# Hybrid recurrent and windowed-attention layer with a top-4 mixture of experts

A Trainium2 kernel in raw Bass, and a series of changes to it. Each change is traced through the code, then its result is given.

The kernel normalises and projects 520 token rows, runs a gated recurrent mixer beside windowed attention, adds the output projection, and then applies a top-4 mixture of 32 experts. Weights pass through `ring`, twelve SBUF slots that SP fills and the tensor engine reads; `pieces_used` counts the slots it has finished with. In the expert phase GpSimd gathers rows into `xg` and scatters results from `yrow`, the tensor engine transposes and multiplies, VectorE builds slot lists and adds biases, and ScalarE applies the sigmoid and writes `yrow`. Each engine runs its own instruction stream, with runtime loops over passes and over experts or expert pairs. Explicit semaphore waits, many with register values, are what orders the engines and DMAs.

## The inputs

The reference program's inputs, by name, type and shape:

~~~text
x_prompt: float32 [1, 512, 1024]
x_sample: float32 [8, 1, 1024]
state_C: float32 [1, 8, 4, 64, 128]
state_n: float32 [1, 8, 4, 64]
state_m: float32 [1, 8, 4]
cache_k: float32 [1, 8, 128, 2, 64]
cache_v: float32 [1, 8, 128, 2, 64]
rel_bias: float32 [32, 8]
norm1: float32 [1, 1024]
w_in: float32 [1, 1024, 2312]
b_if: float32 [1, 8]
m_gain: float32 [1, 512]
sinks: float32 [1, 8]
w_out: float32 [1, 1024, 1024]
norm2: float32 [1, 1024]
w_router: float32 [1, 1024, 32]
b_router: float32 [1, 32]
w_gate: float32 [1, 32, 1024, 1024]
b_gate: float32 [1, 32, 1024]
w_up: float32 [1, 32, 1024, 1024]
b_up: float32 [1, 32, 1024]
w_down: float32 [1, 32, 1024, 1024]
b_down: float32 [1, 32, 1024]
final_norm: float32 [1024]
~~~

## The kernel

This version passes the check below. Parts that the changes do not touch are left out, as marked.

~~~python
from contextlib import ExitStack
import concourse.bass as bass
from concourse import mybir
F32 = mybir.dt.float32
I32 = mybir.dt.int32
U32 = mybir.dt.uint32
ALU = mybir.AluOpType
ACT = mybir.ActivationFunctionType
AX_X = mybir.AxisListType.X
P = 128
D = 1024
KC = D // P
T = 512
NB = 8
TT = T + NB
NT = T // P
NTILE = NT + 1
HALF = TT // 2
MH, DK, DV = 4, 64, 128
AH, KV, HD = 8, 2, 64
GRP = AH // KV
WIN = 128
NE, TOPK = 32, 4
FB = D // P
CAP = 96
PASSES = -(-TT // CAP)
RING = 12
PIECE = 2048
N_IN = 9
N_OUT = 4
N_FIRST = N_IN + N_OUT
EPS = 1e-5
LIMIT, ALPHA = 7.0, 1.702
NEG = -1e30
RLEN = 383
NBUCKET, MAXDIST = 32, 128
BIG = 1.0e6
ROWS = TT * TOPK
ZQ, ZK, ZV, ZO, ZAQ, ZAK, ZAV, NZ = 0, 2, 4, 8, 12, 16, 17, 18
def rows(i):
    return P if i < NT else NB
def count_passes(most):
    return (most + (CAP - 1)) // CAP
def alone(eng, sem, value):
    value = eng.to_reg(value)
    eng.wait_ge(sem, 1)
    eng.wait_ge(sem, value)
def bucket_starts():
    half = NBUCKET // 2
    ratio = (MAXDIST / half) ** (1.0 / (NBUCKET - half))
    starts = list(range(half))
    for b in range(NBUCKET - half):
        edge = half * ratio ** b
        starts.append(half if b == 0 else int(edge) + 1)
    return starts + [MAXDIST + 1]
def hybrid_step(nc, a, o):
    with ExitStack() as ctx:
        def sb(name, shape, dt=F32):
            return ctx.enter_context(nc.sbuf_tensor(name, shape, dt))
        def sem(name):
            return ctx.enter_context(nc.semaphore(name))
        ring = sb("ring", [P, RING, PIECE])
        reg_a = sb("reg_a", [P, KC * TT])
        reg_z = sb("reg_z", [P, NZ * TT])
        reg_x = sb("reg_x", [P, 2048])
        reg_t = sb("reg_t", [P, 4120])
        reg_b = sb("reg_b", [P, 2048])
        reg_w = sb("reg_w", [P, 2048])
        reg_p = sb("reg_p", [P, 1536])
        reg_c = sb("reg_c", [P, 2304])
        xnT = reg_a[:, :].rearrange("p (c t) -> p c t", c=KC)
        mixT = xnT
# ... lines 73 to 106 left out
        bias = reg_b[:, :].rearrange("p (h k) -> p h k", h=AH)
        xhat = reg_b[:, :].rearrange("p (b n) -> p b n", b=2)
        wexp = reg_w[:, 0:1024].rearrange("p (b n) -> p b n", b=2)
        neg_m = reg_w[:, 1024:1536]
# ... lines 111 to 128 left out
        eU = reg_c[:, 1536:2304].rearrange("p (c n) -> p c n", c=KC)
        y_all = ring[:, 0:10, :].rearrange("p (i s) n -> p i (s n)", s=2)
        gates = sb("gates", [8, TT])
        ident = sb("ident", [P, P])
        ones = reg_t[:, 2560:2688]
        tri = reg_t[:, 2688:2816]
        cols = sb("cols", [P, 20])
        small = sb("small", [P, 96])
        ssq, rstd = small[:, 0:8], small[:, 8:16]
        sink_bc = small[:, 16:24]
# ... lines 139 to 141 left out
        b_if = small[0:8, 88:89]
        eps_col = small[:, 89:90]
        gsc = sb("gsc", [P, 24])
        d_in = reg_t[:, 400:464]
        q16, k16, n16, kw16 = d_in[:, 0:16], d_in[:, 16:32], d_in[:, 32:48], d_in[:, 48:64]
        part = reg_t[:, 0:132]
        part2 = part[:, 0:130]
        vrep = reg_t[:, 132:264]
        dl = reg_t[0:64, 264:400]
        ds = sb("ds", [64, 24])
        wif_v = reg_p[:, 960:1024].rearrange("p (c n) -> p c n", c=KC)
        idx8 = sb("idx8", [P, 8], U32)
        slot_tok = sb("slot_tok", [P, 2], U32)
        slot_dst = sb("slot_dst", [P, 2], U32)
        slot_gate = sb("slot_gate", [P, 2])
        slot_tmp = sb("slot_tmp", [P, 2])
        count_i = sb("count_i", [1, 1], I32)
        r32 = reg_w[0:32, 0:136]
        d32 = reg_w[0:32, 136:160]
        h_state = [reg_x[0:DK, h * (DV + 1):(h + 1) * (DV + 1)] for h in range(MH)]
        ak_last = reg_p[:, 1024:1152]
        junk = reg_c[:, 0:D]
        h32 = reg_w[0:32, 160:288]
        s32 = reg_w[0:32, 288:416]
        q64 = reg_w[0:64, 416:480]
        q2 = reg_w[0:64, 480:608]
        kv16 = reg_w[0:16, 608:736]
        kvown = reg_w[0:64, 736:864]
        qbd = reg_w[:, 864:928]
        sT = reg_w[:, 928:992]
        pT = reg_w[:, 992:1056]
        oT = reg_w[:, 1056:1120]
# ... lines 174 to 181 left out
        kvm = reg_w[0:64, 1710:1712]
        kvi = sb("kvi", [64, 2], I32)
        negsel = reg_p[0:4, 432:944]
        ps = [ctx.enter_context(nc.psum_tensor(f"ps{n}", [P, 512], F32)) for n in range(8)]
        def dram(name, shape):
            return nc.dram_tensor(name, shape, F32).ap()
# ... lines 188 to 191 left out
        sc_mix = dram("sc_mix", (2, NB, 512))
        xhat_rows = dram("xhat_rows", (TT, D))
        moe_rows = dram("moe_rows", (ROWS, D))
        piece_in = [sem(f"piece_in_{s}") for s in range(RING)]
        pieces_used = sem("pieces_used")
        x_in = [sem("x_in_0"), sem("x_in_1")]
        consts_in, relT_in, cache_in = sem("consts_in"), sem("relT_in"), sem("cache_in")
# ... lines 199 to 218 left out
        otok_ready, oT_psum, mixa_ready = sem("otok_ready"), sem("oT_psum"), sem("mixa_ready")
        sample_dve, sample_act, sample_pe = sem("sample_dve"), sem("sample_act"), sem("sample_pe")
        (dabs_ready, q2_ready, dpart_ready, dm_ready, dstate_ready, dss_ready, dh_ready, qbd_ready, dlogit_ready,
         datt_ready) = ((sample_dve, n + 1) for n in range(10))
        dln_ready, dw_ready, vrep_ready, sT_ready, dprob_ready, dpT_ready, doT_ready = (
            (sample_act, n + 1) for n in range(7))
        rep_psum, dsum_psum, own_psum, srow_psum, dpT_psum, do_psum, orow_psum = (
            (sample_pe, n + 1) for n in range(7))
        drms_ready = sem("drms_ready")
        zs_psum, zs_ready, zs_out, dec_in = sem("zs_psum"), sem("zs_ready"), sem("zs_out"), sem("dec_in")
        dstate_out = sem("dstate_out")
        kc_psum, kc_ready, ks_psum = sem("kc_psum"), sem("kc_ready"), sem("ks_psum")
        mixs_out, mixs_in, mixs_psum, mixs_ready = sem("mixs_out"), sem("mixs_in"), sem("mixs_psum"), sem("mixs_ready")
        xr_in = [sem("xr_in_0"), sem("xr_in_1")]
        y_psum, y_ready, rms2_ready = sem("y_psum"), sem("y_ready"), sem("rms2_ready")
        xhat_ready, xhat_out = sem("xhat_ready"), [sem("xhat_out_0"), sem("xhat_out_1")]
        x2_psum, x2_ready = sem("x2_psum"), sem("x2_ready")
        lg_psum, top_ready, gexp_ready = sem("lg_psum"), sem("top_ready"), sem("gexp_ready")
        sel_ready, rank_psum, count_ready = sem("sel_ready"), sem("rank_psum"), sem("count_ready")
        late_in, bias_rows_in, eb_psum, eb_ready = sem("late_in"), sem("bias_rows_in"), sem("eb_psum"), sem("eb_ready")
        onehot_ready, list_psum, slots_ready = sem("onehot_ready"), sem("list_psum"), sem("slots_ready")
        rows_in = [sem("rows_in_0"), sem("rows_in_1")]
        ex_psum, ex_ready = sem("ex_psum"), sem("ex_ready")
        g_ready, sg_ready = sem("g_ready"), sem("sg_ready")
        h_ready, yT_ready = sem("h_ready"), sem("yT_ready")
        yt_psum, yrow_ready = sem("yt_psum"), sem("yrow_ready")
        rows_out = [sem("rows_out_0"), sem("rows_out_1")]
        last_in = [sem(f"last_in_{i}") for i in range(NTILE)]
        pair_ready, fsum_ready = sem("pair_ready"), sem("fsum_ready")
        frms_ready, fin_ready, fin_out = sem("frms_ready"), sem("fin_ready"), sem("fin_out")
        w_in = a["w_in"][0].rearrange("(c p) n -> p c n", p=P)
        w_out = a["w_out"][0].rearrange("(c p) n -> p c n", p=P)
        x_p, x_s = a["x_prompt"][0], a["x_sample"].rearrange("b t d -> (b t) d")
        cut = [0, 256, 512, 768, 1024, 1280, 1544, 1800, 2056]
        GATE_COL = 1536
        def x_rows(i):
            return x_p[i * P:(i + 1) * P, :] if i < NT else x_s
        def landed(k):
            return piece_in[k % RING], 16 * (k // RING + 1)
        def piece(k):
            return ring[:, k % RING, :]
        CONSTS = 6
        DEC_IN = 12
        block = ctx.enter_context(nc.Block())
        @block.sync
        def _(sp):
            def load_first(k):
                if k >= RING:
                    sp.wait_ge(pieces_used, k - RING + 1)
                if k < N_IN:
                    dst = piece(k).rearrange("p (c n) -> p c n", c=KC)
                    src = w_in[:, :, cut[k]:cut[k] + 256]
                else:
                    c = 2 * (k - N_IN)
                    dst = piece(k).rearrange("p (c n) -> p c n", c=2)
                    src = w_out[:, c:c + 2, :]
                sp.dma_start(dst, src).then_inc(landed(k)[0], 16)
            for i in range(NTILE):
                if i >= 2:
                    sp.wait_ge(xT_psum, 2 * (i - 1))
                    sp.wait_ge(rms_ready, i - 1)
                sp.dma_start(xbuf[0:rows(i), i % 2, :], x_rows(i)).then_inc(x_in[i % 2], 16)
                if i == 1:
                    for k in range(4):
                        load_first(k)
            for k in range(4, N_FIRST):
                load_first(k)
            def load_experts(base):
                with sp.Fori(0, NE) as e:
                    used = sp.snap(e * RING + base * RING)
                    for k in range(RING):
                        m, c = k // 4, 2 * (k % 4)
                        w = a[("w_gate", "w_up", "w_down")[m]][0].rearrange("e (c p) n -> p e c n", p=P)
                        alone(sp, pieces_used, used + k + 2)
                        slot = (N_FIRST + k) % RING
                        sp.dma_start(ring[:, slot, :].rearrange("p (c n) -> p c n", c=2),
                                     w[:, bass.ds(e, 1), c:c + 2, :].rearrange("p e c n -> p (e c) n")
                                     ).then_inc(piece_in[slot], 16)
            load_experts(0)
            sp.wait_ge(count_ready, 1)
            most = sp.value_load(count_i[0:1, 0:1], min_val=0, max_val=TT)
            turns = sp.snap(count_passes(most) * NE)
            all_used, out_0, out_1 = sp.snap(turns * RING + N_FIRST), sp.snap(turns * 8), sp.snap(turns * 8 + 16)
            with sp.Fori(1, PASSES) as again:
                with sp.If(again * CAP < most):
                    load_experts(again * NE)
            alone(sp, pieces_used, all_used)
            alone(sp, rows_out[0], out_0)
            alone(sp, rows_out[1], out_1)
            for i in range(NTILE):
                src = moe_rows[i * P * TOPK:(i * P + rows(i)) * TOPK, :].rearrange("(p k) n -> p (k n)", k=TOPK)
                sp.dma_start(y_all[0:rows(i), i, :], src).then_inc(last_in[i], 16)
        @block.gpsimd
        def _(pool):
            pool.memset(ident[:, :], 0.0)
            pool.drain()
            pool.affine_select(ident[:, :], ident[:, :], [[-1, P]], ALU.not_equal, 1.0, base=0,
                               channel_multiplier=1).then_inc(ident_made, 1)
            pool.memset(negsel[:, :], 0.0)
            pool.memset(v_tok[:, :, :, DV:DV + 1], 1.0)
            pool.memset(bias_rows, NEG)
            pool.drain()
            neg_v = negsel[:, :].rearrange("p (h n) -> p h n", h=MH)
            pool.affine_select(neg_v, neg_v, [[1, MH], [0, P]], ALU.not_equal, -1.0, base=0, channel_multiplier=-1)
# ... lines 323 to 338 left out
            pool.iota(kvi[:, 0:1], [[0, 1]], base=0, channel_multiplier=1)
            pool.memset(slot_dst[:, :].bitcast(I32), 2 * ROWS)
            pool.memset(slot_gate[:, :], 0.0)
            pool.drain()
# ... lines 343 to 366 left out
                      allow_small_or_imprecise_dtypes=True)
            pool.drain()
            pool.engine_nop().then_inc(iotas_made, 1)
            def gather(u, t1):
                alone(pool, slots_ready, t1)
                pool.indirect_dma_start(
                    xg[0:CAP, u, :], None, xhat_rows[:, :],
                    bass.IndirectOffsetOnAxis(slot_tok[0:CAP, u:u + 1], 0),
                    bounds_check=TT - 1, oob_is_err=False).then_inc(rows_in[u], 16)
            def scatter(u, t1):
                alone(pool, yrow_ready, t1)
                pool.indirect_dma_start(
                    moe_rows[:, :], bass.IndirectOffsetOnAxis(slot_dst[0:CAP, u:u + 1], 0),
                    yrow[0:CAP, u, :], None,
                    bounds_check=ROWS - 1, oob_is_err=False).then_inc(rows_out[u], 16)
            pool.wait_ge(xhat_out[0], 16 * 3)
            pool.wait_ge(xhat_out[1], 16 * 2)
            pool.wait_ge(count_ready, 1)
            most = pool.value_load(count_i[0:1, 0:1], min_val=0, max_val=TT)
            turns = pool.snap(count_passes(most) * NE)
            turns1 = pool.snap(turns + 1)
            gather(0, 1)
            with pool.Fori(0, PASSES) as again:
                with pool.If(again * CAP < most):
                    with pool.Fori(0, NE // 2) as pair:
                        t = [pool.snap(again * NE + pair * 2 + k) for k in range(4)]
                        for u in range(2):
                            scatter(1 - u, t[u + 1])
                            alone(pool, ex_psum, t[u])
                            gather(1 - u, t[u + 2])
            scatter(1, turns1)
            for i in range(NTILE):
                r = rows(i)
                pool.wait_ge(last_in[i], 16)
                pool.tensor_tensor(y_all[0:r, i, 2048:3072], y_all[0:r, i, 2048:3072], y_all[0:r, i, 3072:4096],
                                   ALU.add).then_inc(pair_ready, 1)
        @block.scalar
        def _(act):
            slow = dict(allow_slow_non_contiguous=True)
            def rms(col, n):
                act.drain()
                return act.activation(col, col, ACT.Sqrt, bias=eps_col[0:col.shape[0], :], scale=1.0 / n)
            act.dma_start(relT, a["rel_bias"].rearrange("b h -> h b"), **slow).then_inc(relT_in, 16)
            vec = reg_w[0:20, 0:P]
# ... lines 411 to 430 left out
            for j in range(NZ + 1):
                act.wait_ge(proj_psum, j + 1)
                pair = 2 * (j % 2)
                for half in range(2):
                    cs = slice(half * HALF, (half + 1) * HALF)
                    if j == 0:
                        last = act.activation(gates[:, cs], ps[pair + half][0:8, 0:HALF], ACT.Identity, bias=b_if)
                    else:
                        b = j - 1
                        f = ACT.Sigmoid if ZO <= b < ZAQ else ACT.Copy
                        sc = DK ** -0.5 if ZK <= b < ZV else 1.0
                        last = act.activation(zT[:, b, cs], ps[pair + half][:, 0:HALF], f, scale=sc)
                last.then_inc(proj_ready, 1)
            act.drain()
            for n in range(4):
                act.wait_ge(zs_psum, n + 1)
                w = 512 if n < 3 else 264
                act.activation(zs[:, n * 512:n * 512 + w], ps[4 + n % 2][0:NB, 0:w], ACT.Copy).then_inc(zs_ready, 1)
            act.wait_ge(zs_ready, 4)
# ... lines 450 to 542 left out
            act.wait_ge(*dlogit_ready)
            act.activation(dl[:, 0:129], dl[:, 0:129], ACT.Exp, bias=ds[:, 1:2], accum_out=ds[:, 2:3])
            act.activation(ds[:, 3:4], ds[:, 5:6], ACT.Exp, bias=ds[:, 1:2]).then_inc(sample_act, 1)
            act.wait_ge(*dpT_psum)
            act.activation(pT, ps[5][:, 256:320], ACT.Copy).then_inc(sample_act, 1)
# ... lines 548 to 555 left out
            act.wait_ge(bias_out, 16)
            skew = bass.AP(sc_bias.tensor, P - 1, [[RLEN - 1, P], [P * RLEN, AH], [1, 2 * P]])
            act.dma_start(bias, skew).then_inc(bias_in, 16)
            n = 0
            for i in range(NT):
                for h in range(AH):
                    n += 1
                    lo = P if i == 0 else 0
                    c = (n - 1) % 2
                    act.wait_ge(logit_ready, n)
# ... lines 566 to 580 left out
            act.wait_ge(pk_out, 32)
            act.dma_start(br_bc, a["b_router"].to_broadcast([P, NE])).then_inc(late_in, 16)
            for m, name in enumerate(("b_gate", "b_up", "b_down")):
                act.wait_ge(eb_psum, m)
                act.dma_start(fb, a[name][0].rearrange("e (c p) -> (e c) p", p=P).rearrange("(n q) p -> q n p", n=2)
                              ).then_inc(bias_rows_in, 16)
            for i in range(NTILE):
                r = rows(i)
                act.wait_ge(y_ready, i + 1)
                if i + 2 < NTILE:
                    act.dma_start(xbuf[0:rows(i + 2), i % 2, :], x_rows(i + 2)).then_inc(xr_in[i % 2], 16)
                act.drain()
                act.activation(junk[0:r, :], y1[0:r, i, :], ACT.Square, accum_out=ssq[0:r, i:i + 1])
                rms(ssq[0:r, i:i + 1], D).then_inc(rms2_ready, 1)
                act.wait_ge(xhat_ready, i + 1)
                act.dma_start(xhat_rows[i * P:i * P + r, :], xhat[0:r, i % 2, :]).then_inc(xhat_out[i % 2], 16)
                act.wait_ge(top_ready, i + 1)
                act.activation(gexp[0:r, :], top8[0:r, 0:4], ACT.Exp, bias=rs1[0:r, 0:1],
                               accum_out=rs1[0:r, 1:2]).then_inc(gexp_ready, 1)
            act.wait_ge(count_ready, 1)
            most = act.value_load(count_i[0:1, 0:1], min_val=0, max_val=TT)
            turns = act.snap(count_passes(most) * NE)
            def rows_of(u, t):
                act.wait_ge(yt_psum, t + 1)
                act.activation(yrow[0:CAP, u, 0:512], ps[6][0:CAP, :], ACT.Copy, scale=slot_gate[0:CAP, u:u + 1])
                act.activation(yrow[0:CAP, u, 512:1024], ps[7][0:CAP, :], ACT.Copy,
                               scale=slot_gate[0:CAP, u:u + 1]).then_inc(yrow_ready, 1)
            with act.Fori(0, PASSES) as again:
                with act.If(again * CAP < most):
                    with act.Fori(0, NE // 2) as pair:
                        t0 = act.snap(again * NE + pair * 2)
                        t8 = act.snap(t0 * 8)
                        for u in range(2):
                            act.wait_ge(g_ready, t0 + u + 1)
                            act.activation(eS, eG, ACT.Sigmoid, scale=ALPHA).then_inc(sg_ready, 1)
                            act.wait_ge(rows_out[1 - u], t8)
                            rows_of(1 - u, t0 + u)
            act.wait_ge(rows_out[1], turns * 8)
            rows_of(1, turns)
            for i in range(NTILE):
# ... lines 621 to 625 left out
                act.wait_ge(fin_ready, i + 1)
                dst = o["y_prompt"][0, i * P:(i + 1) * P, :] if i < NT else o["y_sample"].rearrange("b t d -> (b t) d")
                act.dma_start(dst, y1[0:r, i, :]).then_inc(fin_out, 16)
            act.wait_ge(fin_out, 16 * NTILE)
# ... lines 630 to 632 left out
        def _(dve):
# ... lines 634 to 637 left out
            def norm_rows(i):
                r = rows(i)
                dve.wait_ge(rms_ready, i + 1)
                dve.reciprocal(ssq[0:r, i:i + 1], ssq[0:r, i:i + 1])
                dve.drain()
                dve.tensor_scalar(xbuf[0:r, i % 2, :], xbuf[0:r, i % 2, :], ssq[0:r, i:i + 1], None,
                                  ALU.mult).then_inc(xn_ready, 1)
            def evac_xT(i):
                r = rows(i)
                for q in range(2):
                    n = 2 * i + q
                    dve.wait_ge(xT_psum, n + 1)
                    dve.tensor_tensor(xnT[:, 4 * q:4 * q + 4, i * P:i * P + r],
                                      ps[4 + q][:, 0:4 * P].rearrange("p (c t) -> p c t", c=4)[:, :, 0:r],
                                      cols[:, 4 * q:4 * q + 4].unsqueeze(2).to_broadcast([P, 4, r]),
                                      ALU.mult).then_inc(xT_ready, 1)
# ... lines 654 to 684 left out
            def weights(h, kb, n):
                if n > 2:
                    dve.wait_ge(num_kb, n - 2)
                w = wexp[:, (n - 1) % 2, 0:T - kb * P]
                dve.tensor_scalar(w, neg_m[:, kb * P:T], u_tok[:, kb, h:h + 1], 0.0, ALU.add,
                                  ALU.min).then_inc(wpre_ready, 1)
# ... lines 691 to 819 left out
            dve.drain()
            dve.tensor_scalar(ds[:, 1:2], ds[:, 0:1], ds[:, 5:6], -1.0, ALU.max, ALU.mult).then_inc(sample_dve, 1)
            dve.wait_ge(*dprob_ready)
            dve.tensor_tensor(ds[:, 6:7], ds[:, 2:3], ds[:, 3:4], ALU.add)
# ... lines 824 to 828 left out
            for g in range(KV):
                dve.scalar_tensor_tensor(a64, ps[7][0:64, P + g * HD:P + (g + 1) * HD], kvm[:, g:g + 1], a64,
                                         ALU.mult, ALU.add)
                dve.drain()
            dve.tensor_scalar(a64, a64, ds[:, 6:7], None, ALU.mult).then_inc(sample_dve, 1)
            dve.wait_ge(bias_in, 16)
            dve.wait_ge(bias_out, 16)
            n = 0
            for i in range(NT):
                lo = P if i == 0 else 0
                for h in range(AH):
                    n += 1
# ... lines 841 to 877 left out
                dve.tensor_copy(eb[:, m, :], ps[7][:, 0:256]).then_inc(eb_ready, 1)
            dve.wait_ge(iotas_made, 1)
            dve.wait_ge(late_in, 48)
            for i in range(NTILE):
                r = rows(i)
                dve.wait_ge(y_psum, i + 1)
                dve.wait_ge(xr_in[i % 2], 16 * (i // 2 + 1))
                for q in range(2):
                    cs = slice(512 * q, 512 * q + 512)
                    last = dve.tensor_tensor(y1[0:r, i, cs], xbuf[0:r, i % 2, cs], ps[2 * (i % 2) + q][0:r, :], ALU.add)
                last.then_inc(y_ready, 1)
                dve.wait_ge(rms2_ready, i + 1)
                dve.reciprocal(ssq[0:r, i:i + 1], ssq[0:r, i:i + 1])
                dve.drain()
                if i >= 2:
                    dve.wait_ge(xhat_out[i % 2], 16 * (i // 2))
                dve.tensor_scalar(xhat[0:r, i % 2, :], y1[0:r, i, :], ssq[0:r, i:i + 1], None,
                                  ALU.mult).then_inc(xhat_ready, 1)
                for q in range(2):
                    dve.wait_ge(x2_psum, 2 * i + q + 1)
                    dve.tensor_tensor(x2T[:, 4 * q:4 * q + 4, 0:r],
                                      ps[4 + q][:, :].rearrange("p (c t) -> p c t", c=4)[:, :, 0:r],
                                      cols[:, 8 + 4 * q:12 + 4 * q].unsqueeze(2).to_broadcast([P, 4, r]),
                                      ALU.mult).then_inc(x2_ready, 1)
                dve.wait_ge(lg_psum, i + 1)
                dve.tensor_tensor(lg[0:r, :], ps[6][0:r, 0:NE], br_bc[0:r, :], ALU.add)
                dve.drain()
                dve.max(top8[0:r, :], lg[0:r, :])
                dve.drain()
                dve.max_index(idx8[0:r, :], top8[0:r, :], lg[0:r, :])
                dve.tensor_scalar(rs1[0:r, 0:1], top8[0:r, 0:1], -1.0, None, ALU.mult).then_inc(top_ready, 1)
# ... lines 909 to 937 left out
            for i in range(NTILE):
                r = rows(i)
                dve.tensor_scalar(rank[0:r, i, 0:NE], rank[0:r, i, 0:NE], -1.0, None, ALU.add)
            dve.tensor_copy(count_i[0:1, 0:1], count_f[0:1, :])
            dve.drain()
            dve.tensor_scalar(rank[:, :, NE:NE + 1], rank[:, :, 0:1], -float(CAP), None, ALU.add)
            dve.memset(eYT[:, 1, :, :], 0.0).then_inc(count_ready, 1)
            dve.drain()
            def one_hot(u, e):
                for i in range(NTILE):
                    r = rows(i)
                    last = dve.tensor_scalar(onehot[0:r, u, i, :], iota_cap[0:r, :], rank[0:r, i, e], None, ALU.is_equal)
                last.then_inc(onehot_ready, 1)
            def slots(u, t):
                dve.wait_ge(list_psum, t + 1)
                l_ps = ps[4][0:CAP, 384:387]
                dve.tensor_copy(slot_tok[0:CAP, u:u + 1], l_ps[:, 0:1])
                dve.tensor_copy(slot_gate[0:CAP, u:u + 1], l_ps[:, 2:3])
                dve.tensor_scalar(slot_tmp[0:CAP, u:u + 1], l_ps[:, 1:2], 0.0, BIG, ALU.is_equal, ALU.mult)
                dve.drain()
                dve.scalar_tensor_tensor(slot_dst[0:CAP, u:u + 1], l_ps[:, 1:2], -1.0, slot_tmp[0:CAP, u:u + 1],
                                         ALU.add, ALU.add).then_inc(slots_ready, 1)
            def evac_x(u, t):
                dve.wait_ge(ex_psum, t + 1)
                for q in range(2):
                    last = dve.tensor_tensor(
                        eXT[:, u, 4 * q:4 * q + 4, :], ps[6 + q][:, 0:4 * CAP].rearrange("p (c n) -> p c n", c=4),
                        cols[:, 8 + 4 * q:12 + 4 * q].unsqueeze(2).to_broadcast([P, 4, CAP]), ALU.mult)
                last.then_inc(ex_ready, 1)
            def add_bias(out, bank, m, e, q):
                return dve.tensor_tensor(
                    out[:, 4 * q:4 * q + 4, :], ps[bank + q][:, 0:4 * CAP].rearrange("p (c n) -> p c n", c=4),
                    eb[:, m, bass.ds(e * FB + 4 * q, 4)].unsqueeze(2).to_broadcast([P, 4, CAP]), ALU.add)
# ... lines 971 to 974 left out
            with dve.Fori(0, PASSES) as again:
                with dve.If(again * CAP < most):
                    with dve.Fori(0, NE // 2) as pair:
                        t0 = dve.snap(again * NE + pair * 2)
                        t8 = dve.snap(t0 * 8)
                        for u in range(2):
# ... lines 981 to 983 left out
                            one_hot(1 - u, bass.ds(pair * 2 + (u + 1), 1))
                            dve.wait_ge(pieces_used, used + 4)
                            add_bias(eG, 0, 0, e, 0)
                            add_bias(eG, 0, 0, e, 1)
# ... lines 988 to 990 left out
                            dve.tensor_tensor(eS, eS, eG, ALU.mult)
                            dve.wait_ge(yrow_ready, t + 1)
                            dve.wait_ge(rows_out[1 - u], t8 + 16)
                            slots(1 - u, t + 1)
                            dve.wait_ge(pieces_used, used + 8)
                            for q in range(2):
                                uq = eU[:, 4 * q:4 * q + 4, :]
# ... lines 998 to 1003 left out
                            evac_x(1 - u, t + 1)
                            dve.wait_ge(pieces_used, used + 12)
                            add_bias(eYT[:, u], 4, 2, e, 0)
                            add_bias(eYT[:, u], 4, 2, e, 1).then_inc(yT_ready, 1)
# ... lines 1008 to 1024 left out
        def _(pe):
            def mm(out, lhsT, rhs, start=True, stop=True):
                return pe.matmul(out, lhsT, rhs, start=start, stop=stop, skip_group_check=True)
            def tr(out, in_, k):
                return pe.transpose(out, in_, ident[0:k, 0:k])
            def use(k):
                pe.wait_ge(*landed(k))
# ... lines 1032 to 1045 left out
            for j in range(NZ + 1):
# ... lines 1047 to 1061 left out
                if j and b % 2:
                    pe.wait_ge(proj_psum, j + 1)
                    tr(ps[7][0:1, 0:1], ident[0:1, 0:1], 1).then_inc(pieces_used, 1)
            pe.wait_ge(proj_ready, NZ + 1)
            order = [ZQ, ZQ + 1, ZK, ZK + 1, ZV, ZV + 1, ZV + 2, ZV + 3, ZAQ, ZAQ + 1, ZAQ + 2, ZAQ + 3, ZAK, ZAV]
# ... lines 1067 to 1098 left out
            def scores(h, kb):
                n = NT * h + kb + 1
                rs, blk = slice((h % 2) * DK, (h % 2) * DK + DK), h // 2
                if n > 2:
                    pe.wait_ge(wgt_ready, n - 2)
                mm(ps[4 + (n - 1) % 2][:, 0:T - kb * P], zT[rs, ZK + blk, kb * P:(kb + 1) * P],
                   zT[rs, ZQ + blk, kb * P:T]).then_inc(score_psum, 1)
# ... lines 1106 to 1145 left out
            def sample_scores(b):
                pe.wait_ge(kc_ready, b + 1)
                mm(ps[7][:, b * 8:b * 8 + 8], kT_s[:, b % 2, :], qbd[:, b * 8:b * 8 + 8]).then_inc(ks_psum, 1)
# ... lines 1149 to 1169 left out
            def att_scores(n):
                i, h = divmod(n - 1, AH)
                rs, g = slice((h % 2) * HD, (h % 2) * HD + HD), h // GRP
                keys = zT[rs, ZAK, 0:T] if g == h % 2 else ak_swap[rs, :]
                c, lo = (n - 1) % 2, (P if i == 0 else 0)
                if n > 2:
                    pe.wait_ge(logit_ready, n - 2)
                mm(ps[4 + c][:, lo:256], zT[rs, ZAQ + h // 2, i * P:(i + 1) * P],
                   keys[:, (i - 1) * P + lo:(i + 1) * P]).then_inc(s_psum, 1)
            def att_pT(n):
                i = (n - 1) // AH
                c = (n - 1) % 2
                pe.wait_ge(prob_ready, n)
                if n > 2:
                    pe.wait_ge(pT_ready, n - 2)
                for kb in range(1 if i == 0 else 0, 2):
                    last = tr(ps[2 + c][:, kb * P:(kb + 1) * P], prob[:, c, kb * P:(kb + 1) * P], P)
                last.then_inc(pT_psum, 1)
# ... lines 1188 to 1223 left out
            for m in range(3):
                pe.wait_ge(bias_rows_in, 16 * (m + 1))
                if m:
                    pe.wait_ge(eb_ready, m)
                else:
                    pe.wait_ge(mixa_ready, NT)
                for q in range(2):
# ... lines 1231 to 1235 left out
            def project(i):
                r = rows(i)
                if i >= 2:
                    pe.wait_ge(y_ready, i - 1)
                for c in range(KC):
                    k = N_IN + c // 2
                    use(k)
                    w = piece(k).rearrange("p (c n) -> p c n", c=2)
                    for q in range(2):
                        last = mm(ps[2 * (i % 2) + q][0:r, :], mixT[:, c, i * P:i * P + r],
                                  w[:, c % 2, q * 512:(q + 1) * 512], start=(c == 0), stop=(c == KC - 1))
                last.then_inc(y_psum, 1)
            def route(i):
                r = rows(i)
                pe.wait_ge(xhat_ready, i + 1)
                for q in range(2):
                    if i:
                        pe.wait_ge(x2_ready, 2 * (i - 1) + q + 1)
                    for c in range(4):
                        last = tr(ps[4 + q][:, c * P:c * P + r], xhat[0:r, i % 2, (4 * q + c) * P:(4 * q + c + 1) * P], r)
                    last.then_inc(x2_psum, 1)
                pe.wait_ge(x2_ready, 2 * i + 2)
                pe.wait_ge(top_ready, i)
                for c in range(KC):
# ... lines 1260 to 1266 left out
            for k in range(N_OUT):
                tr(ps[7][0:1, 0:1], ident[0:1, 0:1], 1).then_inc(pieces_used, 1)
            route(NTILE - 1)
            pe.wait_ge(sel_ready, 1)
# ... lines 1271 to 1274 left out
                mm(ps[6][0:r, 64 + i * NE:64 + (i + 1) * NE], tri[0:r, 0:r], chosen[0:r, i, :], start=(i == 0), stop=True)
            for i in range(NTILE):
                r = rows(i)
                last = mm(ps[6][:, 224:256], ones[0:r, :], chosen[0:r, i, :], start=(i == 0), stop=(i == NTILE - 1))
            last.then_inc(rank_psum, 1)
            def make_list(u, t, e):
                pe.wait_ge(onehot_ready, t + 1)
                pe.wait_ge(slots_ready, t)
                for i in range(NTILE):
                    r = rows(i)
                    last = mm(ps[4][0:CAP, 384:387], onehot[0:r, u, i, :],
                              route_v[0:r, i, e, :].rearrange("p a c -> p (a c)"), start=(i == 0), stop=(i == NTILE - 1))
                last.then_inc(list_psum, 1)
            def transpose_rows(u, landed_rows, t):
                pe.wait_ge(rows_in[u], landed_rows)
                pe.wait_ge(yrow_ready, t)
                for c in range(KC):
                    last = tr(ps[6 + c // 4][:, (c % 4) * CAP:(c % 4 + 1) * CAP], xg[0:CAP, u, c * P:(c + 1) * P], CAP)
                last.then_inc(ex_psum, 1)
            def transpose_back(u, t):
                pe.wait_ge(yT_ready, t)
                pe.wait_ge(ex_ready, t + 1)
                for c in range(KC):
                    last = tr(ps[6 + c // 4][0:CAP, (c % 4) * P:(c % 4 + 1) * P], eYT[:, u, c, :], P)
                last.then_inc(yt_psum, 1)
            pe.wait_ge(count_ready, 1)
            make_list(0, 0, slice(0, 1))
            transpose_rows(0, 16, 0)
            most = pe.value_load(count_i[0:1, 0:1], min_val=0, max_val=TT)
            turns = pe.snap(count_passes(most) * NE)
            def products(t16, k0, bank, moving):
                for k in range(k0, k0 + 4):
                    slot = (N_FIRST + k) % RING
                    pe.wait_ge(piece_in[slot], t16 + 16 * (1 + (N_FIRST - 1 - slot) // RING + 1))
                    w = ring[:, slot, :].rearrange("p (c n) -> p c n", c=2)
                    for cc in range(2):
                        c = 2 * (k - k0) + cc
                        for f in range(FB):
                            last = mm(ps[bank + f // 4][:, (f % 4) * CAP:(f % 4 + 1) * CAP],
                                      w[:, cc, f * P:(f + 1) * P], moving(c), start=(c == 0 and f % 4 == 0),
                                      stop=(c == KC - 1))
                    last.then_inc(pieces_used, 1)
            with pe.Fori(0, PASSES) as again:
                with pe.If(again * CAP < most):
                    with pe.Fori(0, NE // 2) as pair:
                        t0 = pe.snap(again * NE + pair * 2)
                        for u in range(2):
                            t = t0 + u
                            t16 = pe.snap(t * 16)
                            pe.wait_ge(ex_ready, t + 1)
                            pe.wait_ge(g_ready, t)
                            products(t16, 0, 0, lambda c: eXT[:, u, c, :])
                            transpose_back(1 - u, t)
                            make_list(1 - u, t + 1, bass.ds(pair * 2 + (u + 1), 1))
                            pe.wait_ge(h_ready, t * 2)
                            products(t16, 4, 2, lambda c: eXT[:, u, c, :])
                            transpose_rows(1 - u, t0 * 8 + (16 if u == 0 else 32), t + 1)
                            pe.wait_ge(slots_ready, t + 2)
                            pe.wait_ge(h_ready, t * 2 + 2)
                            products(t16, 8, 4, lambda c: eHT[:, u, c, :])
            transpose_back(1, turns)
_INS = ["x_prompt", "x_sample", "state_C", "state_n", "state_m", "cache_k", "cache_v", "rel_bias", "norm1", "w_in",
        "b_if", "m_gain", "sinks", "w_out", "norm2", "w_router", "b_router", "w_gate", "b_gate", "w_up", "b_up",
        "w_down", "b_down", "final_norm"]
_OUTS = {"y_prompt": (1, T, D), "y_sample": (NB, 1, D), "p_C": (1, 1, MH, DK, DV), "p_n": (1, 1, MH, DK),
         "p_m": (1, 1, MH), "p_k": (1, 1, WIN, KV, HD), "p_v": (1, 1, WIN, KV, HD), "s_C": (1, NB, MH, DK, DV),
         "s_n": (1, NB, MH, DK), "s_m": (1, NB, MH), "s_k": (1, NB, WIN, KV, HD), "s_v": (1, NB, WIN, KV, HD)}
def kernel(**inputs):
# ... lines 1343 to 1347 left out
    for name in _INS:
        x = np.ascontiguousarray(inputs[name])
        arrays[f"in_{name}"] = x
        ins[name] = nc.dram_tensor(f"in_{name}", x.shape, mybir.dt.from_np(x.dtype), kind="ExternalInput").ap()
    for name, shape in _OUTS.items():
        outs[name] = nc.dram_tensor(f"out_{name}", shape, F32, kind="ExternalOutput").ap()
# ... lines 1354 to 1357 left out
~~~

## The check

Each version is built for the chip and then run in the instruction-level simulator with its race detector on. The run must end, and the outputs must be finite and agree with the reference within bounds. A version can fail by a data race (a PSUM bank conflict among them), a semaphore race, a deadlock, NaN or inf, wrong values, a read of memory that it has not written, or a refusal by the build. The simulator fills memory that was never written with NaN and refuses most reads of bytes that still belong to an earlier tile.

## Change 1, to the kernel above

~~~diff
--- before.py
+++ after.py
@@ -42,9 +42,8 @@
 def count_passes(most):
     return (most + (CAP - 1)) // CAP
 def alone(eng, sem, value):
-    value = eng.to_reg(value)
+    eng.wait_ge(sem, value)
     eng.wait_ge(sem, 1)
-    eng.wait_ge(sem, value)
 def bucket_starts():
     half = NBUCKET // 2
     ratio = (MAXDIST / half) ** (1.0 / (NBUCKET - half))
@@ -231,8 +230,7 @@
         mixs_out, mixs_in, mixs_psum, mixs_ready = sem("mixs_out"), sem("mixs_in"), sem("mixs_psum"), sem("mixs_ready")
         xr_in = [sem("xr_in_0"), sem("xr_in_1")]
         y_psum, y_ready, rms2_ready = sem("y_psum"), sem("y_ready"), sem("rms2_ready")
-        xhat_ready, xhat_out = sem("xhat_ready"), [sem("xhat_out_0"), sem("xhat_out_1")]
-        x2_psum, x2_ready = sem("x2_psum"), sem("x2_ready")
+        xhat_ready, xhat_out, x2_psum, x2_ready = sem("xhat_ready"), sem("xhat_out"), sem("x2_psum"), sem("x2_ready")
         lg_psum, top_ready, gexp_ready = sem("lg_psum"), sem("top_ready"), sem("gexp_ready")
         sel_ready, rank_psum, count_ready = sem("sel_ready"), sem("rank_psum"), sem("count_ready")
         late_in, bias_rows_in, eb_psum, eb_ready = sem("late_in"), sem("bias_rows_in"), sem("eb_psum"), sem("eb_ready")
@@ -302,9 +300,9 @@
             with sp.Fori(1, PASSES) as again:
                 with sp.If(again * CAP < most):
                     load_experts(again * NE)
-            alone(sp, pieces_used, all_used)
-            alone(sp, rows_out[0], out_0)
-            alone(sp, rows_out[1], out_1)
+            sp.wait_ge(pieces_used, all_used)
+            sp.wait_ge(rows_out[0], out_0)
+            sp.wait_ge(rows_out[1], out_1)
             for i in range(NTILE):
                 src = moe_rows[i * P * TOPK:(i * P + rows(i)) * TOPK, :].rearrange("(p k) n -> p (k n)", k=TOPK)
                 sp.dma_start(y_all[0:rows(i), i, :], src).then_inc(last_in[i], 16)
@@ -379,8 +377,7 @@
                     moe_rows[:, :], bass.IndirectOffsetOnAxis(slot_dst[0:CAP, u:u + 1], 0),
                     yrow[0:CAP, u, :], None,
                     bounds_check=ROWS - 1, oob_is_err=False).then_inc(rows_out[u], 16)
-            pool.wait_ge(xhat_out[0], 16 * 3)
-            pool.wait_ge(xhat_out[1], 16 * 2)
+            pool.wait_ge(xhat_out, 16 * NTILE)
             pool.wait_ge(count_ready, 1)
             most = pool.value_load(count_i[0:1, 0:1], min_val=0, max_val=TT)
             turns = pool.snap(count_passes(most) * NE)
@@ -392,7 +389,7 @@
                         t = [pool.snap(again * NE + pair * 2 + k) for k in range(4)]
                         for u in range(2):
                             scatter(1 - u, t[u + 1])
-                            alone(pool, ex_psum, t[u])
+                            pool.wait_ge(ex_psum, t[u])
                             gather(1 - u, t[u + 2])
             scatter(1, turns1)
             for i in range(NTILE):
@@ -593,7 +590,7 @@
                 act.activation(junk[0:r, :], y1[0:r, i, :], ACT.Square, accum_out=ssq[0:r, i:i + 1])
                 rms(ssq[0:r, i:i + 1], D).then_inc(rms2_ready, 1)
                 act.wait_ge(xhat_ready, i + 1)
-                act.dma_start(xhat_rows[i * P:i * P + r, :], xhat[0:r, i % 2, :]).then_inc(xhat_out[i % 2], 16)
+                act.dma_start(xhat_rows[i * P:i * P + r, :], xhat[0:r, i % 2, :]).then_inc(xhat_out, 16)
                 act.wait_ge(top_ready, i + 1)
                 act.activation(gexp[0:r, :], top8[0:r, 0:4], ACT.Exp, bias=rs1[0:r, 0:1],
                                accum_out=rs1[0:r, 1:2]).then_inc(gexp_ready, 1)
@@ -890,7 +887,7 @@
                 dve.reciprocal(ssq[0:r, i:i + 1], ssq[0:r, i:i + 1])
                 dve.drain()
                 if i >= 2:
-                    dve.wait_ge(xhat_out[i % 2], 16 * (i // 2))
+                    dve.wait_ge(xhat_out, 16 * (i - 1))
                 dve.tensor_scalar(xhat[0:r, i % 2, :], y1[0:r, i, :], ssq[0:r, i:i + 1], None,
                                   ALU.mult).then_inc(xhat_ready, 1)
                 for q in range(2):
~~~

The change makes `alone` wait for its value before 1 and without `to_reg`, replaces several `alone` calls by plain waits, and merges the two `xhat_out` semaphores into one. Two things are to be checked: whether every register-valued wait still holds back the DMA that depends on it, and whether `xhat_out` at `16 * (i - 1)` proves that the store from `xhat` slot `i % 2` has finished.

After the edit `alone` emits `eng.wait_ge(sem, value)` and then `eng.wait_ge(sem, 1)`, both ahead of the DMA on its issuing queue. The semaphores only rise, so passing both means the value was reached. `all_used`, `out_0`, `out_1` and `t[u]` reach their plain waits unchanged, so the register waits hold.

Activation issues store `i` from `xhat[0:r, i % 2, :]` once `xhat_ready` is `i + 1`, and every store adds 16 to the one `xhat_out`. Between stores 0 and 1 its loop waits for `top_ready` and `y_ready`, not for store 0. DVE raises `xhat_ready` to 2 in turn 1, so both stores can be in flight when it waits at `i == 2` for `16 * (i - 1)`, which is 16.

The Trainium skill's page "DMA: Bandwidth & Descriptors" says that a later DMA's engine completions can fill an earlier one's count on a shared semaphore. Sixteen can thus include store 1's increments while store 0 still reads slot 0, which the next `tensor_scalar` overwrites. Pool's `16 * NTILE` needs all five stores and is safe.

Verdict: it fails with a semaphore race.

Result: the version failed with a semaphore race.

~~~text
SemaphoreRace: DVE (I-1860) waits for semaphore $191 xhat_out >= 16, which can be met by Activation (I-1000) (incremented it to 16) and also by Activation (I-1010) (incremented it to 32): on hardware the wait may pass after either.
~~~

## Change 2, to the kernel above

~~~diff
--- before.py
+++ after.py
@@ -42,9 +42,8 @@
 def count_passes(most):
     return (most + (CAP - 1)) // CAP
 def alone(eng, sem, value):
-    value = eng.to_reg(value)
+    eng.wait_ge(sem, value)
     eng.wait_ge(sem, 1)
-    eng.wait_ge(sem, value)
 def bucket_starts():
     half = NBUCKET // 2
     ratio = (MAXDIST / half) ** (1.0 / (NBUCKET - half))
@@ -302,9 +301,9 @@
             with sp.Fori(1, PASSES) as again:
                 with sp.If(again * CAP < most):
                     load_experts(again * NE)
-            alone(sp, pieces_used, all_used)
-            alone(sp, rows_out[0], out_0)
-            alone(sp, rows_out[1], out_1)
+            sp.wait_ge(pieces_used, all_used)
+            sp.wait_ge(rows_out[0], out_0)
+            sp.wait_ge(rows_out[1], out_1)
             for i in range(NTILE):
                 src = moe_rows[i * P * TOPK:(i * P + rows(i)) * TOPK, :].rearrange("(p k) n -> p (k n)", k=TOPK)
                 sp.dma_start(y_all[0:rows(i), i, :], src).then_inc(last_in[i], 16)
~~~

The change makes `alone` wait for its value before 1 and without `to_reg`, and turns the three `alone` calls before the final `moe_rows` loads into plain waits. Two things are to be checked: whether the loads into `y_all` start only after `pieces_used` and both `rows_out` semaphores reach their totals, and whether each DMA behind `alone` is still held until its semaphore reaches the register value.

`y_all` is `ring[:, 0:10, :]`, so the final loads overwrite weight slots. `pieces_used` gets 9 increments under `if j and b % 2:`, 4 from the `N_OUT` loop and 12 per expert turn from three `products` calls: `turns * RING + N_FIRST`. Each expert pair scatters once per slot, which gives `turns * 8` on each `rows_out`, and `scatter(1, turns1)` adds 16 to slot 1. The totals count every increment, so no subset meets them. The Trainium skill's page "DMA: Bandwidth & Descriptors" puts semaphore waits on the issuing sequencer before dispatch, and the three waits precede the loads on SP. The dropped wait for 1 is covered: 2080 choices over 32 experts force at least one pass, so the totals are at least 397, 256 and 272.

The remaining `alone` calls take `used + k + 2`, `t1` and `t[u]`, built from values snapped on their own engine or, in the first `gather`, the constant 1. Each semaphore only rises, so a wait for the value and a wait for 1 pass together exactly when the count reaches the larger one, in either order. Each DMA behind them stays held.

Verdict: it passes the check.

Result: the version passed the check.

## Change 3, to the kernel above

~~~diff
--- before.py
+++ after.py
@@ -42,9 +42,8 @@
 def count_passes(most):
     return (most + (CAP - 1)) // CAP
 def alone(eng, sem, value):
-    value = eng.to_reg(value)
+    eng.wait_ge(sem, value)
     eng.wait_ge(sem, 1)
-    eng.wait_ge(sem, value)
 def bucket_starts():
     half = NBUCKET // 2
     ratio = (MAXDIST / half) ** (1.0 / (NBUCKET - half))
@@ -392,7 +391,7 @@
                         t = [pool.snap(again * NE + pair * 2 + k) for k in range(4)]
                         for u in range(2):
                             scatter(1 - u, t[u + 1])
-                            alone(pool, ex_psum, t[u])
+                            pool.wait_ge(ex_psum, t[u])
                             gather(1 - u, t[u + 2])
             scatter(1, turns1)
             for i in range(NTILE):
~~~

The change makes `alone` wait for its value before 1 and without `to_reg`, and turns the `ex_psum` wait between `scatter` and `gather` into a plain one. Two things are to be checked: whether `gather` overwrites an `xg` slot only after the transposes counted by `ex_psum` have read it, and whether `alone` still holds each DMA until its semaphore reaches the register value.

`transpose_rows(0, 16, 0)` raises `ex_psum` to 1 before the loop, and turn `t` raises it to `t + 2`. Numbering the transposed blocks from 0, block `j` uses `xg` slot `j % 2` and brings the count to `j + 1`. In turn `t = t0 + u` Pool gathers block `t + 1` into slot `1 - u`, last read for block `t - 1`, whose count is `t`. `t[u]` is exactly `t`. The increment sits on the last of eight transposes, and the Trainium skill's page "TensorE: Matmul & The Clock Gate" says matmuls complete in program order. At `t = 0` the plain wait asks for 0 instead of 1, but slot 1 has had no earlier block, and the `scatter` in front has waited for `yrow_ready` at 1, which `rows_of` raises only after `transpose_back` has waited for `ex_ready`, and so `ex_psum`, at 1.

`alone` still guards the piece loads with `used + k + 2`, `gather` and `scatter` with `t1`, and the final loads with their totals. All these semaphores only rise. Waiting for the value and then for 1 therefore passes at the same count as the opposite order, and both waits stand before the DMA on its queue. Each DMA remains held to its register value.

Verdict: it passes the check.

Result: the version passed the check.

## Change 4, to the kernel above

~~~diff
--- before.py
+++ after.py
@@ -1287,7 +1287,7 @@
                 last.then_inc(list_psum, 1)
             def transpose_rows(u, landed_rows, t):
                 pe.wait_ge(rows_in[u], landed_rows)
-                pe.wait_ge(yrow_ready, t)
+                pe.wait_ge(ex_ready, t)
                 for c in range(KC):
                     last = tr(ps[6 + c // 4][:, (c % 4) * CAP:(c % 4 + 1) * CAP], xg[0:CAP, u, c * P:(c + 1) * P], CAP)
                 last.then_inc(ex_psum, 1)
~~~

In `transpose_rows` the change replaces the wait for `yrow_ready` at `t` by a wait for `ex_ready` at `t`. Two things are to be checked: whether `ex_ready` can reach `t` at each call of `transpose_rows`, and whether `rows_of` is ordered to finish reading `ps[6]` and `ps[7]` before the transposes overwrite them.

The first call, `transpose_rows(0, 16, 0)`, waits for `ex_ready` at 0, which always holds. In turn `t` the call passes `t + 1`. PE has already executed `pe.wait_ge(ex_ready, t + 1)` at the head of that turn, and again inside `transpose_back(1 - u, t)`. The count never falls, so the new wait cannot block.

`rows_of(1 - u, t)` reads `ps[6]` and then `ps[7]` on ScalarE's strict FIFO queue, and its second activation raises `yrow_ready` to `t + 1`. The transposes that overwrite those banks still wait for `rows_in[1 - u]` at `t0 * 8 + 16` or `t0 * 8 + 32`. Slot 1 has had `t0 / 2 + 1` gathers by then and slot 0, with the initial one, `t0 / 2 + 2`; at 16 each, these thresholds require the gather of this very turn.

Pool issues that gather after `scatter(1 - u, t[u + 1])`, whose `alone(pool, yrow_ready, t1)` has `t1` equal to `t + 1`. The chain is therefore `yrow_ready`, gather issue, `rows_in`, transposes. The reads of both banks finish before the overwrite without a direct `yrow_ready` wait on PE.

Verdict: it passes the check.

Result: the version passed the check.

## Change 5, on top of change 2

~~~diff
--- before.py
+++ after.py
@@ -391,7 +391,7 @@
                         t = [pool.snap(again * NE + pair * 2 + k) for k in range(4)]
                         for u in range(2):
                             scatter(1 - u, t[u + 1])
-                            alone(pool, ex_psum, t[u])
+                            pool.wait_ge(ex_psum, t[u])
                             gather(1 - u, t[u + 2])
             scatter(1, turns1)
             for i in range(NTILE):
~~~

The change replaces the `alone` call on `ex_psum`, between `scatter` and `gather` in the pool loop, by a plain wait for `t[u]`. Two things are to be checked: whether the plain wait correctly precedes the register-valued `slots_ready` wait inside `gather`, and whether `ex_psum` at `t[u]` proves that the `xg` slot about to be overwritten has been read.

The list `t` is snapped at the head of the pair body: four separate values, `again * NE + pair * 2` plus 0 to 3. Pool's queue then holds `pool.wait_ge(ex_psum, t[u])`, the two `slots_ready` waits of `gather`, and the indirect DMA. The waits are on different semaphores and use different values, so passing one does not satisfy the other. In turn `t = t0 + u` they require `ex_psum` at `t` and `slots_ready` at `t + 2`, and the DMA is behind both.

PE numbers its `xg` blocks from 0 in slots `j % 2`, and `last.then_inc(ex_psum, 1)` brings the count to `j + 1` after block `j`. The gather loads block `t + 1` into slot `1 - u`, last read for block `t - 1`. Count `t` proves that read, because matmuls complete in program order. At `t = 0` the wait for 0 passes at once, and slot 1 has no earlier block. The `scatter` in front has already waited for `yrow_ready` at `t + 1`, which `rows_of` raises only after `transpose_back` has waited for `ex_ready`, and so `ex_psum`, at `t + 1`; the plain wait therefore passes at once and cannot close a circle.

Verdict: it passes the check.

Result: the version passed the check.
